# A change to a kernel

A Trainium2 kernel in raw Bass. Each change is traced through the code before it is run; then its result is given, and at the end why.

## The inputs

From the reference program:

~~~python
D_MODEL = 1024
BATCH = 1
SEQ = 2048
DEPTH = 1
CHUNK = 64
D_MIX = D_MODEL
HEAD_DIM = 64
NORM_EPS = 1e-6
RWKV_WIDTH = D_MIX // 2
RWKV_HEADS = RWKV_WIDTH // HEAD_DIM
DECAY_LORA = 32
ICLR_LORA = 32
GATE_LORA = 96
RWKV_COLS = 3 * RWKV_WIDTH + DECAY_LORA + ICLR_LORA + GATE_LORA
GN_EPS = 64e-5
ATT_WIDTH = D_MIX - RWKV_WIDTH
ATT_Q_HEADS = ATT_WIDTH // HEAD_DIM
ATT_KV_HEADS = 2
ATT_GROUP = ATT_Q_HEADS // ATT_KV_HEADS
WINDOW = 128
WINDOW_CHUNKS = WINDOW // CHUNK
KEY_BAND = WINDOW_CHUNKS * CHUNK
ATT_COLS = (ATT_Q_HEADS + 2 * ATT_KV_HEADS) * HEAD_DIM
IN_COLS = RWKV_COLS + ATT_COLS
REL_BUCKETS = 32
REL_MAX_DIST = 128
NEG_INF = -1e30
N_GROUPS = 4
EXPERTS_PER_GROUP = 8
N_EXPERTS = N_GROUPS * EXPERTS_PER_GROUP
TOP_K = 2
D_EXPERT = D_MODEL // 2
ROW_BLOCK = 128
kernel_name = "hybrid_rwkv7_swa_sink_hmoe_block"
~~~

## The kernel

This version passes the check below. Parts that the changes do not touch are left out, as marked.

~~~python
from contextlib import ExitStack
import numpy as np
import concourse.bass as bass
from concourse import mybir
F32 = mybir.dt.float32
I32 = mybir.dt.int32
U32 = mybir.dt.uint32
ALU = mybir.AluOpType
ACT = mybir.ActivationFunctionType
AX = mybir.AxisListType
D = 1024
T = 2048
P = 128
NT = T // P
KD = D // P
CHUNK = 64
HD = 64
C = 512
# ... lines 19 to 21 left out
LORA_G = 96
RW_COLS = 3 * C + LORA_WA + LORA_G
QH, KVH = 8, 2
# ... lines 25 to 29 left out
NG, EG, NE, FE = 4, 8, 32, 512
NR = NG + NE
LANES = 4
LR = P // LANES
# ... lines 34 to 36 left out
COLS_PER_TURN = 8
PIECES = 3
# ... lines 39 to 44 stand in the diff
               ("k_k", CC), ("k_a", CC), ("r_k", CC)):
    COLS[_n] = (_at, _at + _w)
    _at += _w
NCOLS = _at
# ... lines 49 to 53 left out
NROWS = _at
CONSTS = {}
# ... lines 56 to 62 stand in the diff
PK = {}
_at = 0
# ... lines 65 to 68 left out
NPK = _at
def shape_constants():
    k = np.zeros((P, NCONST), np.float32)
    j, t = np.arange(P)[:, None], np.arange(P)[None, :]
    def put(name, a):
        a0, a1 = CONSTS[name]
        k[:a.shape[0], a0:a1] = a
    put("ident", np.eye(P))
    put("scan", np.tile((np.arange(C) % CHUNK != 0)[None, :], (P, 1)))
# ... lines 78 to 80 left out
    put("level", np.concatenate([(jc // (2 * s) == tc // (2 * s)) & (jc // s % 2 == 0) & (tc // s % 2 == 1)
                                 for s in LEVELS], 1))
# ... lines 83 to 88 stand in the diff
    put("cand_e", (np.arange(P)[:, None] % NE) == np.arange(NE)[None])
    put("cand", np.stack([np.arange(P) // NE, np.arange(P) % NE, np.arange(P)], 1))
    put("iota_l", np.tile(np.arange(P)[None], (P, 1)))
# ... lines 92 to 99 left out
    onehot = (np.arange(32)[:, None, None] == bucket[None]).astype(np.float32)
# ... lines 101 to 118 left out
class Banks:
# ... lines 120 to 124 left out
        at = uses.index(use)
# ... lines 126 to 134 left out
    def wait_full(self, eng, bank, use, t):
        if isinstance(t, int) and t < 0:
            return
        self.sync.wait(eng, f"{self.prefix}{bank}_full", self._nth(bank, use, t) + 1)
    def free(self, ins, bank):
        ins.then_inc(self.sync[f"{self.prefix}{bank}_free"], 1)
    def wait_read(self, eng, bank, use, t):
        if isinstance(t, int) and t < 0:
            return
        self.sync.wait(eng, f"{self.prefix}{bank}_free", self._nth(bank, use, t) + 1)
class Arena:
    def __init__(self, tensor, at=0):
        self.tensor, self.at = tensor, at
    def take(self, width):
        a = self.tensor[:, self.at:self.at + width]
        self.at += width
        return a
def split(ap, a):
    return ap.rearrange("p (a b) -> p a b", a=a)
def per_channel(col, n):
    p, k = col.shape
# ... lines 156 to 235 stand in the diff
            for name in ("raw", "qkv1", "Pm", "kT"):
# ... lines 237 to 241 left out
        def _(dve):
# ... lines 243 to 273 stand in the diff
    B = Banks(S, "a", USES1, nt, ahead=("xT", "r", "k", "v", "lora", "q", "kv"))
    bank = {b: ps[i] for b, i in BANK1.items()}
    k, col, row, pk = V["k"], V["col"], V["row"], V["pk"]
    ident = k("ident")
    heads4 = lambda h: (64 * (h % 2), h // 2)
    ORDER = (("xT", 1), ("x", 2), ("lora1", 0), ("kk", 0), ("att1", 0), ("in_r1", 1), ("in_r2", 1), ("ew1", 0),
# ... lines 280 to 285 left out
    def run(eng, steps):
        def tile(t, parity, front=True, back=True):
            for name, ahead in ORDER:
                if (front if ahead else back) and name in steps:
                    steps[name](t + ahead, (parity + ahead) % 2)
        tile(-1, 1, back=False)
        for t in range(nt - 1):
            tile(t, t % 2)
        tile(nt - 1, 1, front=False)
    with nc.Block() as block:
        @block.sync
        def _(sp):
            def load_x(n, b):
# ... lines 299 to 301 left out
                sp.dma_start(V["x"], dram["x"][bass.ds(n * P, P), :]).then_inc(S["x"], 16)
            def store(t, b):
# ... lines 304 to 306 left out
                sp.dma_start(dram["mid"][bass.ds(t, 1)].rearrange("a p n -> (a p) n"), V["pk_all"]).then_inc(S["stored"], 16)
                if isinstance(t, int) and t == nt - 2:
                    B.wait_full(sp, "A1", "kv", nt - 1)
                    sp.wait_ge(S["stored"], 16 * (nt - 1))
# ... lines 311 to 317 stand in the diff
            run(sp, {"x": load_x, "out": store})
# ... lines 319 to 599 left out
        def _(dve):
# ... lines 601 to 638 left out
                dve.tensor_tensor(split(V["kk"], CC), fk, per_channel(col("k_k"), P), ALU.mult).then_inc(S["kkr"], 1)
# ... lines 640 to 649 left out
                B.free(dve.scalar_tensor_tensor(V["kk"], V["kk"], -1.0, bank["C0"][:, :], ALU.mult, ALU.mult), "C0")
# ... lines 651 to 663 left out
                dve.tensor_tensor(q4(AR[:, :, 0, :]), V["kk"].rearrange("p (c q n) -> p c q n", c=CC, q=2),
                                  Pb[:, :, 0:64].rearrange("p (c q) n -> p c q n", q=2), ALU.mult)
# ... lines 666 to 699 left out
                        dve.tensor_copy(V["bias_v"][0:64, :, 0:64], V["bias_first"][0:64])
# ... lines 701 to 707 left out
            def att5(t, b):
# ... lines 709 to 714 left out
                dve.tensor_tensor(split(pk["ya"], QH), split(bank["C2"][:, :], QH), per_channel(V["den"], HD), ALU.mult).then_inc(S["ya"], 1)
# ... lines 716 to 719 left out
def views(nc, ctx):
    total = 53200
    arena = ctx.enter_context(nc.sbuf_tensor("arena", [P, total], F32))
    V = {}
# ... lines 724 to 726 left out
        V[name] = a.take(w)
# ... lines 728 to 731 left out
    for name in ("s1", "b1"):
        V[name] = a.take(KD)
# ... lines 734 to 739 stand in the diff
    V["bias_first"] = split(a.take(QH * 64), QH)
    V["rksel"] = split(a.take(2 * CC), CC)
# ... lines 742 to 746 left out
        V[name] = a.take(w)
# ... lines 748 to 756 left out
        V[name] = a.take(w)
# ... lines 758 to 761 left out
    V["pk"] = {n: V["pk_all"][:, lo:hi] for n, (lo, hi) in PK.items()}
    V["pk"]["AR_v"] = V["pk"]["AR"].rearrange("p (c e n) -> p c e n", c=CC, e=2)
# ... lines 764 to 774 stand in the diff
_LV = range(1, len(LEVELS))
USES2 = {"Z0": ("M", *(f"z{l}" for l in _LV), "G", "U0", "U1"),
# ... lines 777 to 782 left out
def views2(V, arena, total):
    a = Arena(arena, V["base_end"])
    for name, w in (("w_out", KD * D), ("w_router", KD * NR), ("gt1", D), ("pk0", NPK), ("pk1", NPK), ("MT", 4 * CHUNK * H),
                    ("XX", 2 * C), ("Z", C), *((f"ET{l}", C) for l in _LV), ("G", C), ("U0", C),
                    ("WT", C), ("U", C), ("Stmp", C // 2), ("mu", 8), ("var", 8), ("rsy", 8), ("yc", C), ("sqy", C),
# ... lines 788 to 794 stand in the diff
    for n in ("w_out", "w_router", "yT", "h2T"):
        W[n] = split(W[n], KD)
    for n in ("MT", "Z", *(f"ET{l}" for l in _LV)):
# ... lines 798 to 803 stand in the diff
        pk["AR"] = pk["AR"].rearrange("p (c e n) -> p c e n", c=CC, e=2)
        W["pk"].append(pk)
    for n in ("i8", "ei8"):
        W[n] = W[n].bitcast(U32)
    return W
def pass2(nc, S, ps, V, W, ins, dram, nt):
    B = Banks(S, "b", USES2, nt, ahead=sum((USES2[b] for b in ("Z0", "Z1", "X0", "X1", "YE")), ()))
    bank = {b: ps[i] for b, i in BANK2.items()}
    k, row = V["k"], V["row"]
    ident, level = k("ident"), split(k("level"), len(LEVELS))
    MT, XX, Z, ET = W["MT"], W["XX"], W["Z"], W["ET"]
    X, XT = (lambda rows, h: XX[rows, h // 4, 0, CHUNK * (h % 4):CHUNK * (h % 4) + CHUNK],
             lambda rows, h: XX[rows, h // 4, 1, CHUNK * (h % 4):CHUNK * (h % 4) + CHUNK])
    St = split(V["S"], CC)
    half = lambda h: (64 * (h % 2), h // 2)
# ... lines 819 to 830 stand in the diff
        def tile(t, parity, lo=-1, hi=2):
            for name, ahead in ORDER:
                if lo <= ahead <= hi and name in steps:
                    steps[name](t + ahead, (parity + ahead) % 2)
        tile(-2, 0, lo=2)
        tile(-1, 1, lo=1)
        tile(0, 0, lo=0)
        for t in range(1, nt - 2):
            tile(t, t % 2)
        tile(nt - 2, 0, hi=1)
        tile(nt - 1, 1, hi=0)
        tile(nt, 0, hi=-1)
    with nc.Block() as block:
        @block.sync
        def _(sp):
            def load(n, b):
                B.wait_full(sp, "O0", "yT", n - 2)
                if not isinstance(n, int) or n >= 2:
                    load_pack(sp, S, W, dram, n, b)
                if isinstance(n, int) and n == 0:
                    sp.dma_start(W["w_out"], ins["w_out"].rearrange("(k p) n -> p k n", p=P)).then_inc(S["w_out"], 16)
                fill = NB - FULL_BLOCKS
                if nt == NT:
                    for i in range(fill // NT):
                        sp.dma_start(dram["y"][bass.ds((n * (fill // NT) + FULL_BLOCKS + i) * P, P), :],
                                     V["consts"][:, 0:D]).then_inc(S["y_fill"], 16)
            def residual(t, b):
                S.wait(sp, "x1_out", 16 * t)
                S.wait(sp, "xn2", t)
                sp.dma_start(W["x1"], dram["x"][bass.ds(t * P, P), :]).then_inc(S["xres"], 16)
            def store_x1(t, b):
                S.wait(sp, "x1", t + 1)
                sp.dma_start(dram["x1"][bass.ds(t * P, P), :], W["x1"]).then_inc(S["x1_out"], 16)
# ... lines 864 to 870 stand in the diff
                sp.wait_ge(S["y_fill"], 16 * (NB - FULL_BLOCKS))
        @block.tensor
        def _(pe):
            def wait_pack(n, b):
                S.wait(pe, f"pack{b}", 16 * (n // 2) + 16 if isinstance(n, int) else 8 * (n - b) + 16)
            def M(g):
                def go(n, b):
                    wait_pack(n, b)
                    pk = W["pk"][b]
                    for name in M_BANKS[g]:
                        B.wait_free(pe, name, "M", n)
# ... lines 882 to 909 left out
            def Zl(l):
                def go(n, b):
                    if l > 1:
                        S.wait(pe, "et", 4 * n + l - 1)
                    for g in range(2):
                        if l == 1:
                            S.wait(pe, "et1", 2 * n + g + 1)
                        B.wait_read(pe, f"X{g}", f"x{l - 1}" if l > 1 else "t0", n)
                        B.wait_free(pe, f"Z{g}", f"z{l}", n)
                        blocks(f"Z{g}", lambda rows, h: ET[l][rows, h, :], X, range(4 * g, 4 * g + 4))
                return go
            def Xl(l):
                def go(n, b):
                    for g in range(2):
                        heads = range(4 * g, 4 * g + 4)
                        B.wait_read(pe, f"Z{g}", f"z{l}", n)
                        B.wait_free(pe, f"X{g}", f"x{l}", n)
                        if l < last:
                            blocks(f"X{g}", XT, lambda rows, h: Z[rows, h, :], heads, last=False)
                        blocks(f"X{g}", lambda rows, h: Z[rows, h, :], XT, heads, at=256, first=(l == last))
                return go
# ... lines 931 to 963 left out
            def scan(q, part):
# ... lines 965 to 1012 left out
                                    B.full(mm, name)
# ... lines 1014 to 1019 stand in the diff
                        S.wait(pe, "yr", t + 1)
# ... lines 1021 to 1023 left out
            def o(n0, kk):
                def go(t, b):
# ... lines 1026 to 1032 stand in the diff
                                   start=(kk == 0), stop=(kk == KD - 1))
                    if kk == KD - 1:
                        B.full(mm, name)
                return go
            def h2T(t, b):
# ... lines 1038 to 1044 left out
            def route(t, b):
                B.wait_read(pe, "O1", "hT", t)
                B.wait_free(pe, "O0", "rl", t)
                for kk in range(KD):
# ... lines 1049 to 1055 stand in the diff
                     "route": route})
        @block.scalar
        def _(act):
            def x2(n, b):
                for g in range(2):
                    B.wait_full(act, f"X{g}", "t0", n)
                    B.free(act.activation(XX[:, g, 0, :], bank[f"X{g}"][:, 0:256], ACT.Copy), f"X{g}")
            def Xl(l):
                o = 1 if l == last else 0
                def go(n, b):
                    for g in range(2):
                        B.wait_full(act, f"X{g}", f"x{l}", n)
                        B.free(act.activation(XX[:, g, o:, :], split(bank[f"X{g}"][:, 256 * o:], 2 - o), ACT.Copy), f"X{g}")
                return go
            def Wg(n, b):
                B.wait_full(act, "Z0", "G", n)
                B.free(act.activation(W["G"], bank["Z0"][:, :], ACT.Copy), "Z0")
            def Wt(n, b):
                for q in range(2):
                    B.wait_full(act, f"X{q}", "WT", n)
# ... lines 1076 to 1079 left out
            def yT(t, b):
                for i, name in ((1, "O1"), (0, "O0")):
                    B.wait_full(act, name, "yT", t)
                    B.free(act.activation(W["yT"][:, 4 * i:4 * i + 4, :], split(bank[name][:, :], 4), ACT.Copy), name)
            def norm2(t, b):
# ... lines 1085 to 1090 stand in the diff
                                       scale=V["s2"][:, c:c + 1], bias=V["b2"][:, c:c + 1])
                B.free(a, "O0")
            def pick(t, b):
# ... lines 1094 to 1100 left out
        def _(pool):
# ... lines 1102 to 1106 left out
            def M(g):
                def go(n, b):
                    S.wait(pool, "xt2", 2 * n + g + 1)
                    hd = slice(4 * g, 4 * g + 4)
                    pool.tensor_tensor(ET[1][:, hd, :], MT[:, hd, 0:CHUNK], level[:, 1:2, :].to_broadcast([P, 4, CHUNK]),
                                       ALU.mult).then_inc(S["et1"], 1)
                return go
# ... lines 1114 to 1127 left out
        def _(dve):
            def M(g):
                def go(n, b):
                    for e, name in enumerate(M_BANKS[g]):
                        B.wait_full(dve, name, "M", n)
                        B.free(dve.tensor_tensor(MT.rearrange("p (c e) n -> p c e n", e=2)[:, 2 * g:2 * g + 2, e, :],
                                                 split(bank[name][:, :], 2),
                                                 k("mmask").unsqueeze(1).to_broadcast([P, 2, 4 * CHUNK]), ALU.mult), name)
                    dve.drain()
                    hd = slice(4 * g, 4 * g + 4)
                    xt = split(XX[:, g, 1, :], 4)
                    dve.tensor_tensor(xt, MT[:, hd, 0:CHUNK], level[:, 0:1, :].to_broadcast([P, 4, CHUNK]), ALU.mult)
                    dve.drain()
                    dve.tensor_tensor(xt, xt, k("ident64").unsqueeze(1).to_broadcast([P, 4, CHUNK]),
                                      ALU.add).then_inc(S["xt2"], 1)
                return go
            def Zl(l):
                def go(n, b):
                    for g in range(2):
                        B.wait_full(dve, f"Z{g}", f"z{l}", n)
                        B.free(dve.tensor_tensor(Z[:, 4 * g:4 * g + 4, :], split(bank[f"Z{g}"][:, 0:256], 4),
                                                 k("ident64").unsqueeze(1).to_broadcast([P, 4, CHUNK]), ALU.add), f"Z{g}")
                return go
# ... lines 1151 to 1153 left out
            def scan(q):
                rows = slice(64 * q, 64 * q + 64)
                def go(n, b):
                    if q == 0:
                        dve.drain()
                    for e in range(2):
                        B.wait_full(dve, f"Z{e}", f"U{q}", n)
                        B.free(dve.tensor_tensor(by_head(W["U"])[rows, :, e, :], split(bank[f"Z{e}"][rows, 0:256], CC),
                                                 by_head(W["U0"])[rows, :, e, :], ALU.add), f"Z{e}")
                    B.wait_full(dve, "X1", f"D{q}", n)
                    B.free(dve.tensor_tensor(W["Stmp"], V["S"], bank["X1"][:, 0:256], ALU.add), "X1")
                    dve.drain()
                    pc = W["pk"][b]["PC"].rearrange("p (c q) -> p c q", q=2)[:, :, q:q + 1].to_broadcast([P, CC, HD])
                    dve.tensor_tensor(St, split(W["Stmp"], CC), pc, ALU.mult).then_inc(S["state"], 1)
                return go
            def mean(t, b):
# ... lines 1170 to 1181 left out
                dve.engine_nop().then_inc(S["yc"], 1)
# ... lines 1183 to 1187 left out
            def gn1(t, b):
# ... lines 1189 to 1194 left out
            def gn2(t, b):
# ... lines 1196 to 1198 left out
                dve.drain()
# ... lines 1200 to 1207 stand in the diff
                    B.free(dve.tensor_tensor(W["tmp"][:, cols], bank[f"O{n0}"][:, :], W["gt1"][:, cols], ALU.mult), f"O{n0}")
# ... lines 1209 to 1213 left out
            def h2T(t, b):
                B.wait_full(dve, "O1", "hT", t)
                for c in range(4, KD):
                    i = dve.tensor_scalar(W["h2T"][:, c, :], bank["O1"][:, P * (c - 4):P * (c - 4) + P],
                                          V["s2"][:, c:c + 1], V["b2"][:, c:c + 1], ALU.mult, ALU.add)
                B.free(i, "O1")
            def ss2(t, b):
                S.wait(dve, "ss2", t + 1)
                dve.tensor_scalar(W["ms2"], W["ss2"], 1.0 / D, 1e-6, ALU.mult, ALU.add).then_inc(S["ms2"], 1)
            def norm2(t, b):
# ... lines 1224 to 1227 left out
            def route(t, b):
# ... lines 1229 to 1248 left out
            def weigh(t, b):
# ... lines 1250 to 1265 left out
                dve.tensor_tensor(W["ohs"][:, at], W["oh0"][:, at], W["oh1"][:, at], ALU.add)
                dve.drain()
# ... lines 1268 to 1276 stand in the diff
FLIGHT = 4
DUMP = LANES * SLOT - 2 * PIECE
def views3(V, arena, total):
    W = {}
# ... lines 1281 to 1284 left out
        W[name] = a.take(w)
# ... lines 1286 to 1294 left out
        W[name] = W[name].bitcast(U32)
    for name in ("row_tok", "need", "load", "nblk"):
        W[name] = W[name].bitcast(I32)
    a = Arena(arena, V["base_end"])
    for name in ("oh0", "oh1", "ohs", "pre"):
        W[name] = V["2" + name]
# ... lines 1301 to 1303 left out
        W[name] = a.take(w)
    for name in ("cnt", "nbi", "eb", "pstart"):
        W[name] = a.take(NE)
    W["first_n"] = a.take(2 * NE)
    for name in ("destf", "desti", "lo", "hi", "lane"):
        W[name] = a.take(2 * NT)
    for name in ("qf", "qi", "q2", "q3", "nq", "qend", "jq", "seg_at", "seg_end", "live", "start", "key", "apart", "at0",
                 "wait0"):
        W[name] = a.take(1)
    W["an"], W["less"] = a.take(2), a.take(3)
    for name in ("nbi", "desti", "lo", "hi", "qi", "needi"):
        W[name] = W[name].bitcast(I32)
# ... lines 1316 to 1320 left out
def experts(nc, S, ps, V, W, ins, dram):
# ... lines 1322 to 1324 left out
    ident = k("ident")
    bank = dict(zip(("HA", "HB", "HT", "X0", "X1", "Y0", "Y1"), ps))
    xT, hT, h = split(W["xT"], KD), split(W["hT"], FE // P), W["h"]
    rows = [slice(LR * j, LR * j + LR) for j in range(LANES)]
    slot = [W["slots"][:, SLOT * j:SLOT * j + SLOT] for j in range(LANES)]
    FH = FE // 2
    with nc.Block() as block:
# ... lines 1332 to 1465 left out
        def _(dve):
# ... lines 1467 to 1488 left out
            do(dve.tensor_tensor(te(W["ohs"]), te(ps[0][:, :]), W["pstart"].unsqueeze(1).to_broadcast([P, NT, NE]), ALU.add))
            for c in range(2):
                dve.tensor_tensor(W[f"oh{c}"], W[f"oh{c}"], W["ohs"], ALU.mult)
# ... lines 1492 to 1497 left out
            dve.tensor_scalar(W["lo"], W["desti"], LR - 1, None, ALU.bitwise_and)
            do(dve.tensor_scalar(W["hi"], W["desti"], 5, None, ALU.arith_shift_right))
# ... lines 1500 to 1543 left out
            do(dve.tensor_copy(W["at"][0:1, 1:], ps[3][0:1, 0:NB]))
# ... lines 1545 to 1570 left out
            dve.tensor_copy(W["load"][0:1, 0:NLOAD], ps[4][0:1, 0:NLOAD])
            dve.tensor_copy(W["load"][0:1, 2 * NLOAD:], after)
# ... lines 1573 to 1575 left out
            dve.tensor_tensor(W["load"][0:1, NLOAD:2 * NLOAD], to, W["spare"][0:1, :], ALU.add).then_inc(S["tables"], 1)
# ... lines 1577 to 1581 left out
                dve.tensor_tensor(hi, k("iota_l")[:, 0:NB + 1].unsqueeze(1).to_broadcast([P, COLS_PER_TURN, NB + 1]),
                                  per_channel(W["hif"][:, cols], NB + 1), ALU.is_equal)
                dve.tensor_tensor(lo, k("iota_l").unsqueeze(1).to_broadcast([P, COLS_PER_TURN, P]),
                                  per_channel(W["lof"][:, cols], P), ALU.is_equal)
# ... lines 1586 to 1592 left out
            with dve.Fori(0, NB) as b:
                with dve.If(b < nblk):
                    for g, name in enumerate(("HA", "HB")):
                        cols = slice(FH * g, FH * g + FH)
# ... lines 1597 to 1607 left out
def combine(nc, S, V, W, dram):
    buf = [{n: W["flight"][:, D * (4 * b + i):D * (4 * b + i) + D] for i, n in enumerate(("y0", "y1", "sum", "res"))}
           for b in range(FLIGHT)]
    def run(eng, step):
        for t in range(FLIGHT):
            step(t, t)
        with eng.Fori(1, NT // FLIGHT - 1) as u:
            for b in range(FLIGHT):
                step(FLIGHT * u + b, b)
        for t in range(NT - FLIGHT, NT):
            step(t, t % FLIGHT)
# ... lines 1619 to 1625 stand in the diff
            for r in range(2):
                sp.wait_ge(S[f"piece{r}"], 8 * NLOAD + 16)
        @block.gpsimd
        def _(pool):
            def step(t, b):
                S.wait(pool, "summed", t - FLIGHT + 1)
                S.wait(pool, "rows_of", t + 1)
                pool.sem_inc(S["pool_passed"], 1)
                for c in range(2):
                    pool.indirect_dma_start(buf[b][f"y{c}"], None, dram["y"],
                                            bass.IndirectOffsetOnAxis(ap=W["rows_of"][b][:, c:c + 1],
                                                                      axis=0)).then_inc(S[f"y_in{b}"], 16)
            run(pool, step)
        @block.vector
        def _(dve):
            def rows_of(t, b):
                dve.tensor_copy(W["rows_of"][b], W["dest"][:, bass.ds(2 * t, 2)]).then_inc(S["rows_of"], 1)
            def step(t, b):
                m = buf[b]
                S.wait(dve, f"y_in{b}", 8 * (t - b) + 32)
                S.wait(dve, f"stored_out{b}", 4 * (t - b))
                dve.tensor_scalar(m["sum"], m["y0"], V["top_w"][:, bass.ds(2 * t, 1)], None, ALU.mult)
                dve.drain()
                dve.scalar_tensor_tensor(m["sum"], m["y1"], V["top_w"][:, bass.ds(2 * t + 1, 1)], m["sum"], ALU.mult,
                                         ALU.add)
                dve.drain()
                dve.tensor_tensor(m["sum"], m["sum"], W["gt2"], ALU.mult)
                dve.drain()
                dve.tensor_tensor(m["res"], m["sum"], W["x1"][:, bass.ds(D * t, D)], ALU.add).then_inc(S["summed"], 1)
                if not isinstance(t, int) or t < NT - FLIGHT:
                    rows_of(t + FLIGHT, b)
            for t in range(FLIGHT):
                rows_of(t, t)
            dve.wait_ge(S["gt2"], 16)
# ... lines 1660 to 1662 left out
        def _(act):
            def step(t, b):
                S.wait(act, "summed", t + 1)
                act.dma_start(dram["out"][bass.ds(t * P, P), :], buf[b]["res"]).then_inc(S[f"stored_out{b}"], 16)
            run(act, step)
            for b in range(FLIGHT):
                act.wait_ge(S[f"stored_out{b}"], 4 * NT)
def program(nc, ins, out, nt=NT, stages=9):
    with ExitStack() as ctx:
        S = Sync(nc, ctx)
# ... lines 1673 to 1679 stand in the diff
        W = views2(V, arena, total)
# ... lines 1681 to 1685 left out
        W = views3(V, arena, total)
# ... lines 1687 to 1693 left out
def host_arrays(inputs):
    a = {n: np.asarray(v) for n, v in inputs.items()}
    cols = np.zeros((P, NCOLS), np.float32)
    def col(name, v):
        v = v.reshape(-1)
        lo, hi = COLS[name]
        cols[:, lo:hi] = v.reshape(hi - lo, P).T
# ... lines 1701 to 1706 left out
    rows = np.concatenate([a[n].reshape(-1) for n in ("rwkv_ln_w", "rwkv_ln_b", "q_norm_g", "k_norm_g", "attn_sinks",
                                                      "router_grp_b", "router_exp_b")])[None, :]
    b = a["ada_b"].reshape(6, D)
# ... lines 1710 to 1716 stand in the diff
def kernel(**inputs):
# ... lines 1718 to 1721 left out
    ins = {n: nc.dram_tensor(n, v.shape, mybir.dt.from_np(v.dtype), kind="ExternalInput").ap() for n, v in arrays.items()}
# ... lines 1723 to 1726 left out
~~~

## The check

Each version is built for the chip and then run in the instruction-level simulator with its race detector on. The run must end, and the outputs must be finite and agree with the reference within bounds. A version can fail by a data race, a semaphore race, a deadlock, NaN or inf, wrong values, a read of memory that it has not written, or a refusal by the build. The simulator fills memory that was never written with NaN and refuses most reads of bytes that still belong to an earlier tile.

## Change 1, to the kernel above

~~~diff
--- before.py
+++ after.py
@@ -39,6 +39,10 @@
 PIECE = 4096
 NLOAD = PIECES * (NE + LANES)
 LEVELS = (1, 2, 4, 8, 16, 32)
+ADA_PIECES = (0, 1, 2, 3, 4, 5, 6, 7, 8, 9, 10, 11)
+MOD1 = 4
+MOD_COLS = {0: ("b1", 0), 1: ("b1", 4), 2: ("s1", 0), 3: ("s1", 4), 6: ("b2", 0), 7: ("b2", 4), 8: ("s2", 0), 9: ("s2", 4)}
+MOD_GATES = {4: ("gt1", 0), 5: ("gt1", 512), 10: ("gt2", 0), 11: ("gt2", 512)}
 COLS = {}
 _at = 0
 for _n, _w in (("c", KD), ("ada_b", 48), ("n1g", KD), ("n2g", KD), ("mix", NF), ("w0", CC), ("a0", CC),
@@ -56,7 +60,7 @@
 _at = 0
 for _n, _w in (("ident", P), ("scan", C), ("mmask", 4 * CHUNK), ("level", len(LEVELS) * CHUNK), ("ident64", CHUNK), ("headsel", 2),
                ("before", P), ("ones", P), ("iota_e", NE), ("group_e", NE), ("cand_e", NE),
-               ("cand", 3), ("iota_l", P), ("token", NT), ("sel8", C)):
+               ("cand", 3), ("iota_l", P), ("token", NT), ("sel8", C), ("every32", P)):
     CONSTS[_n] = (_at, _at + _w)
     _at += _w
 NCONST = _at
@@ -83,6 +87,7 @@
     put("ident64", jc == tc)
     put("headsel", (np.arange(P)[:, None] // HD) == np.arange(2)[None, :])
     put("before", j < t)
+    put("every32", np.broadcast_to(j % LR == 0, (P, P)))
     put("ones", np.ones((P, P)))
     put("iota_e", np.tile(np.arange(NE)[None], (P, 1)))
     put("group_e", np.tile(np.arange(NE)[None] // EG, (P, 1)))
@@ -156,80 +161,68 @@
     return col.unsqueeze(2).to_broadcast([p, k, n])
 def setup(nc, S, ps, V, ins, dram):
     ada = V["ada_slots"]
-    pieces = [0, 1, 2, 3, 6, 7, 8, 9, 4, 5, 10, 11]
-    ada_v = ins["ada_w"].rearrange("(k p) n -> p k n", p=P)
     w_in_v = ins["w_in"].rearrange("(k p) n -> p k n", p=P)
     col = V["col"]
-    ident = V["k"]("ident")
     nb = 2 * CHUNK * CHUNK // 512
     with nc.Block() as block:
         @block.sync
         def _(sp):
-            sp.dma_start(V["cols"], ins["cols"]).then_inc(S["params"], 16)
-            sp.dma_start(V["rows"], ins["rows"].to_broadcast([P, NROWS])).then_inc(S["params"], 16)
-            sp.dma_start(V["rel_bias"][0:32, :], ins["rel_bias"]).then_inc(S["params"], 16)
-            sp.dma_start(V["consts"], ins["consts"]).then_inc(S["params"], 16)
-            sp.wait_ge(S["params"], 64)
+            sp.dma_start(V["cols"], ins["cols"]).then_inc(S["cols"], 16)
+            sp.dma_start(V["rel_bias"][0:32, :], ins["rel_bias"]).then_inc(S["onehot"], 16)
             sp.dma_start(V["onehot"][0:32, :], ins["onehot"]).then_inc(S["onehot"], 16)
-            for n, piece in enumerate(pieces):
+            for n in range(MOD1):
                 if n >= 2:
                     sp.wait_ge(S["ada_used"], n - 1)
-                sp.dma_start(ada[n % 2], ada_v[:, :, 512 * piece:512 * piece + 512]).then_inc(S[f"ada_in{n % 2}"], 16)
-                if n >= 2 and n - 2 < KD:
-                    sp.dma_start(V["w_in"][:, n - 2, :], w_in_v[:, n - 2, :]).then_inc(S["w_in"], 16)
-                if n == 6:
-                    sp.wait_ge(S["bias_mm"], nb)
-                    sp.wait_ge(S["bias_copied"], nb)
-                    sp.dma_start(dram["bias"], V["bias_sb"][0:QH, :]).then_inc(S["bias_out"], 16)
-                    sp.dma_start(V["gt"], ins["gate_b"].to_broadcast([P, 2 * D])).then_inc(S["gate_b"], 16)
-            back = dram["bias"].rearrange("h (i j) -> i h j", i=CHUNK)
-            sp.wait_ge(S["bias_out"], 16)
-            sp.wait_ge(S["bias_fill"], 1)
-            for dst, lo, hi in ((V["bias_first"][0:64], 0, 64), (V["bias_v"][0:64, :, 64:128], 64, 128),
-                                (V["bias_v"][64:128, :, 64:192], 0, 128)):
-                sp.dma_start(dst, back[:, :, lo:hi]).then_inc(S["bias_in"], 16)
-            sp.dma_start(V["w2"][0:32, :], ins["w2"]).then_inc(S["params"], 16)
-            sp.dma_start(V["w2"][32:64, :], ins["a2"]).then_inc(S["params"], 16)
-            sp.dma_start(V["g2"][0:LORA_G, :], ins["g2"]).then_inc(S["params"], 16)
-            sp.wait_ge(S["rows_done"], 1)
-            sp.dma_start(dram["gates"], V["gt"]).then_inc(S["gates_out"], 16)
-            sp.wait_ge(S["gates_out"], 16)
+                load_ada(sp, S, ada, ins, n)
+                if n == 0:
+                    sp.dma_start(V["consts"], ins["consts"]).then_inc(S["params"], 16)
+            for kk in range(KD):
+                sp.dma_start(V["w_in"][:, kk, :], w_in_v[:, kk, :]).then_inc(S["w_in"], 16)
+            sp.wait_ge(S["w_in"], 16 * KD)
+            sp.wait_ge(S["params"], 80)
             sp.wait_ge(S["bias_in"], 48)
-            sp.wait_ge(S["w_in"], 16 * KD)
-            sp.wait_ge(S["params"], 112)
         @block.scalar
         def _(act):
-            act.wait_ge(S["params"], 64)
+            act.dma_start(V["rows"], ins["rows"].to_broadcast([P, NROWS])).then_inc(S["params"], 16)
+            act.dma_start(V["w2"][0:32, :], ins["w2"]).then_inc(S["params"], 16)
+            act.dma_start(V["w2"][32:64, :], ins["a2"]).then_inc(S["params"], 16)
+            act.dma_start(V["g2"][0:LORA_G, :], ins["g2"]).then_inc(S["params"], 16)
+            act.wait_ge(S["cols"], 16)
             act.activation(V["csig"], col("c"), ACT.Sigmoid).then_inc(S["csig"], 1)
             for i in range(nb):
                 act.wait_ge(S["bias_mm"], i + 1)
                 act.activation(V["bias_sb"][0:QH, 512 * i:512 * i + 512], ps[i % 2][0:QH, :],
                                ACT.Copy).then_inc(S["bias_copied"], 1)
+            act.wait_ge(S["bias_copied"], nb)
+            act.dma_start(dram["bias"], V["bias_sb"][0:QH, :]).then_inc(S["bias_out"], 16)
+            back = dram["bias"].rearrange("h (i j) -> i h j", i=CHUNK)
+            act.wait_ge(S["bias_fill"], 1)
+            act.wait_ge(S["bias_out"], 16)
+            for dst, lo, hi in ((V["bias_first"][0:64], 0, 64), (V["bias_v"][0:64, :, 64:128], 64, 128),
+                                (V["bias_v"][64:128, :, 64:192], 0, 128)):
+                act.dma_start(dst, back[:, :, lo:hi]).then_inc(S["bias_in"], 16)
         @block.tensor
         def _(pe):
-            pe.wait_ge(S["onehot"], 16)
-            pe.wait_ge(S["cs"], 2)
+            pe.wait_ge(S["onehot"], 32)
             def bias(i):
                 if i >= 2:
                     pe.wait_ge(S["bias_copied"], i - 1)
                 pe.matmul(ps[i % 2][0:QH, :], V["rel_bias"][0:32, :], V["onehot"][0:32, 512 * i:512 * i + 512],
                           start=True, stop=True).then_inc(S["bias_mm"], 1)
-            for n in range(len(pieces)):
-                if n < 4:
-                    for i in range(4):
-                        bias(4 * n + i)
+            for n in range(MOD1):
+                for i in range(4):
+                    bias(4 * n + i)
+                if n == 0:
+                    pe.wait_ge(S["cs"], 2)
+                    pe.wait_ge(S["params"], 16)
                 pe.wait_ge(S[f"ada_in{n % 2}"], 16 * (n // 2 + 1))
-                if n >= 3:
-                    pe.wait_ge(S["mod_read"], n - 2)
-                for k in range(KD):
-                    mm = pe.matmul(ps[2 + n % 3][:, :], V["cs_rows"][:, k, :], ada[n % 2][:, k, :],
-                                   start=(k == 0), stop=(k == KD - 1))
-                mm.then_inc(S["ada_used"], 1)
-                if 1 <= n <= 8:
-                    pe.wait_ge(S["mod_read"], n)
-                    for i in range(4):
-                        tp = pe.transpose(ps[5 + n % 3][:, P * i:P * i + P], V["mod"][n % 2][:, P * i:P * i + P], ident)
-                    tp.then_inc(S["mod_T"], 1)
+                if n >= 2:
+                    pe.wait_ge(S["mod_read"], n - 1)
+                mod_rows(pe, ps[2 + n % 2], V["cs32"], ada[n % 2]).then_inc(S["ada_used"], 1)
+                pe.wait_ge(S["mod_read"], n + 1)
+                if n >= 2:
+                    pe.wait_ge(S["mod_added"], n - 1)
+                mod_cols(pe, ps[4 + n % 2], V["mod"][n % 2], V["k"]("every32")).then_inc(S["mod_T"], 1)
         @block.gpsimd
         def _(pool):
             pool.memset(V["bias"], NEG).then_inc(S["bias_fill"], 1)
@@ -243,31 +236,35 @@
             dve.wait_ge(S["csig"], 1)
             dve.tensor_tensor(V["cs"], V["csig"], col("c"), ALU.mult).then_inc(S["cs"], 1)
             dve.drain()
-            dve.tensor_copy(V["cs_rows"], per_channel(V["cs"], P)).then_inc(S["cs"], 1)
+            dve.tensor_copy(V["cs32"], per_channel(V["cs"], LR)).then_inc(S["cs"], 1)
+            dve.tensor_scalar(V["omka"], col("k_a"), -1.0, 1.0, ALU.mult, ALU.add)
+            for n in range(MOD1):
+                dve.wait_ge(S["ada_used"], n + 1)
+                dve.tensor_copy(V["mod"][n % 2], ps[2 + n % 2][:, :]).then_inc(S["mod_read"], 1)
+                dve.wait_ge(S["mod_T"], n + 1)
+                add_cols(dve, V, n, ps[4 + n % 2]).then_inc(S["mod_added"], 1)
             dve.tensor_tensor(V["rksel"], per_channel(col("r_k"), 2),
                               V["k"]("headsel").unsqueeze(1).to_broadcast([P, CC, 2]), ALU.mult)
-            dve.tensor_scalar(V["omka"], col("k_a"), -1.0, 1.0, ALU.mult, ALU.add)
-            ab = COLS["ada_b"][0]
-            for n in range(len(pieces) + 1):
-                if n < 8:
-                    dve.wait_ge(S["ada_used"], n + 1)
-                    dve.tensor_copy(V["mod"][(n + 1) % 2], ps[2 + n % 3][:, :]).then_inc(S["mod_read"], 1)
-                elif n < len(pieces):
-                    dve.wait_ge(S["ada_used"], n + 1)
-                    dve.wait_ge(S["gate_b"], 16)
-                    cols = slice(512 * (n - 8), 512 * (n - 8) + 512)
-                    dve.tensor_tensor(V["gt"][:, cols], ps[2 + n % 3][:, :], V["gt"][:, cols], ALU.add).then_inc(
-                        S["mod_read"], 1)
-                if 1 <= n <= 8:
-                    dve.wait_ge(S["mod_T"], n)
-                    name, b0 = (("b1", 0), ("s1", 8), ("b2", 24), ("s2", 32))[(n - 1) // 2]
-                    at = 4 * ((n - 1) % 2)
-                    dve.tensor_tensor(V[name][:, at:at + 4].unsqueeze(2), split(ps[5 + n % 3][:, :], 4)[:, :, 0:1],
-                                      V["cols"][:, ab + b0 + at:ab + b0 + at + 4].unsqueeze(2), ALU.add)
             dve.drain()
-            for s, g in (("s1", "n1g"), ("s2", "n2g")):
-                dve.scalar_tensor_tensor(V[s], V[s], 1.0, col(g), ALU.add, ALU.mult)
-            dve.engine_nop().then_inc(S["rows_done"], 1)
+            dve.scalar_tensor_tensor(V["s1"], V["s1"], 1.0, col("n1g"), ALU.add, ALU.mult)
+def load_ada(eng, S, slots, ins, n):
+    eng.dma_start(slots[n % 2].rearrange("p k n -> p (k n)"), ins["ada"][n]).then_inc(S[f"ada_in{n % 2}"], 16)
+def mod_rows(pe, out, cs32, piece):
+    for kk in range(KD // LANES):
+        for j in range(LANES):
+            c = LANES * kk + j
+            mm = pe.matmul(out[LR * j:LR * j + LR, :], cs32[:, c, :], piece[:, c, :], start=(kk == 0),
+                           stop=(kk == KD // LANES - 1))
+    return mm
+def mod_cols(pe, out, rows, every32):
+    for i in range(4):
+        mm = pe.matmul(out[:, 4 * i:4 * i + 4], rows[:, P * i:P * i + P], every32[:, 0:4], start=True, stop=True)
+    return mm
+def add_cols(dve, V, n, sums):
+    name, at = MOD_COLS[n]
+    lo = COLS["ada_b"][0] + 4 * ADA_PIECES[n]
+    return dve.tensor_tensor(V[name][:, at:at + 4].unsqueeze(2), split(sums[:, 0:16], 4)[:, :, 0:1],
+                             V["cols"][:, lo:lo + 4].unsqueeze(2), ALU.add)
 def load_pack(eng, S, W, dram, n, b):
     eng.dma_start(W[f"pk{b}"], dram["mid"][bass.ds(n, 1)].rearrange("a p n -> (a p) n")).then_inc(S[f"pack{b}"], 16)
 def pass1(nc, S, ps, V, W, ins, dram, nt):
@@ -311,7 +308,7 @@
                     for n in range(2):
                         load_pack(sp, S, W, dram, n, n)
                     sp.dma_start(W["w_router"], ins["w_router"].rearrange("(k p) n -> p k n", p=P)).then_inc(S["w_out"], 16)
-                    sp.dma_start(W["gt1"], dram["gates"][:, 0:D]).then_inc(S["w_out"], 16)
+                    sp.dma_start(W["gt1"], ins["gate_b"][:, 0:D].to_broadcast([P, D])).then_inc(S["gate_b"], 16)
             load_x(0, 0)
             sp.dma_start(dram["xn2"][T:T + 1, :].rearrange("o (a n) -> (o a) n", a=4),
                          V["S"][0:4, :]).then_inc(S["zero_row"], 16)
@@ -734,6 +731,7 @@
     V["omka"] = a.take(CC)
     V["minus_half"] = a.take(10)
     V["S"] = a.take(CC * HD)
+    V["cs32"] = split(a.take(KD * LR), KD)
     V["base_end"] = a.at
     V["bias"] = a.take(QH * KEYS)
     V["bias_v"] = split(V["bias"], QH)
@@ -764,11 +762,10 @@
     assert a.at <= total, a.at
     s = Arena(arena, tail)
     V["ada_slots"] = [split(s.take(KD * 512), KD) for _ in range(2)]
-    for name, w in (("csig", KD), ("cs", KD), ("cs_rows", KD * P), ("gt", 2 * D), ("onehot", 2 * CHUNK * CHUNK),
+    for name, w in (("csig", KD), ("cs", KD), ("onehot", 2 * CHUNK * CHUNK),
                     ("rel_bias", QH), ("mod0", 512), ("mod1", 512)):
         V[name] = s.take(w)
     assert s.at <= total, s.at
-    V["cs_rows"] = split(V["cs_rows"], KD)
     V["mod"] = [V["mod0"], V["mod1"]]
     V["bias_sb"] = V["onehot"]
     return V, arena, total
@@ -788,7 +785,8 @@
                     ("vb", C), ("yT", D), ("tmp", D), ("x1", D), ("xn2", D), ("h2T", D), ("junk2", D), ("ss2", 1),
                     ("ms2", 1), ("rs2", 1), ("g8", 8), ("m8", 8), ("i8", 8), ("gid", 1), ("ngm", 1), ("ge", 4), ("gs", 1),
                     ("ex", NE), ("eq", NE), ("off", NE), ("e8", 8), ("ei8", 8), ("dd", 1), ("de", 1), ("w0_", 1),
-                    ("oh0", NT * NE), ("oh1", NT * NE), ("ohs", NT * NE), ("pre", (NT + 1) * NE)):
+                    ("oh0", NT * NE), ("oh1", NT * NE), ("ohs", NT * NE), ("pre", (NT + 1) * NE),
+                    ("ada0", KD * 512), ("ada1", KD * 512), ("mod0", 512), ("mod1", 512), ("gt2", D)):
         V["2" + name] = a.take(w)
     assert a.at <= total, a.at
     W = {n[1:]: v for n, v in V.items() if n[0] == "2"}
@@ -798,6 +796,8 @@
         W[n] = split(W[n], H)
     W["XX"] = W["XX"].rearrange("p (g o n) -> p g o n", g=2, o=2)
     W["ET"] = {l: W[f"ET{l}"] for l in _LV}
+    W["ada"] = [split(W[f"ada{i}"], KD) for i in range(2)]
+    W["mod"] = [W["mod0"], W["mod1"]]
     W["pk"] = []
     for b in range(2):
         pk = {n: W[f"pk{b}"][:, lo:hi] for n, (lo, hi) in PK.items()}
@@ -819,12 +819,17 @@
     hs = lambda h: slice(HD * h, HD * h + HD)
     by_head = lambda ap: ap.rearrange("p (c e n) -> p c e n", c=CC, e=2)
     M_BANKS = (("Z0", "Z1"), ("X0", "X1"))
+    MODS = len(ADA_PIECES) - MOD1
+    def once(step):
+        return lambda n, b: step() if isinstance(n, int) and n == 0 else None
+    def mods(step):
+        return {f"mod{i}": once(lambda i=i: step(i)) for i in range(MODS + 1)}
     chunk = [slice(CHUNK * q, CHUNK * q + CHUNK) for q in range(2)]
     last = len(LEVELS) - 1
-    ORDER = (("Z2", 1), ("ss2", -1), ("X2", 1), ("Z3", 1), ("norm2", -1), ("X3", 1), ("h2T", -1), ("Z4", 1), ("h2", -1),
-             ("X4", 1), ("route", -1), ("Z5", 1), ("gn1", 0), ("X5", 1), ("gn2", 0), ("Wg", 1), ("Yv", 1), ("Wt", 1),
-             ("Wi", 1), ("yT", 0), ("load", 2), ("S0a", 1), ("o0", 0), ("o1", 0), ("S0b", 1), ("pick", -1), ("o2", 0),
-             ("o3", 0), ("S1a", 1), ("o4", 0), ("o5", 0), ("S1b", 1), ("Ma", 2), ("Mb", 2), ("mean", 1), ("o6", 0),
+    ORDER = (("Z2", 1), ("ss2", -1), ("X2", 1), ("mod0", 1), ("Z3", 1), ("norm2", -1), ("X3", 1), ("mod1", 1), ("h2T", -1), ("Z4", 1), ("h2", -1),
+             ("X4", 1), ("mod2", 1), ("route", -1), ("Z5", 1), ("gn1", 0), ("X5", 1), ("mod3", 1), ("gn2", 0), ("Wg", 1), ("Yv", 1), ("Wt", 1),
+             ("Wi", 1), ("mod4", 1), ("yT", 0), ("load", 2), ("S0a", 1), ("mod5", 1), ("o0", 0), ("o1", 0), ("S0b", 1), ("mod6", 1), ("pick", -1), ("o2", 0),
+             ("o3", 0), ("S1a", 1), ("mod7", 1), ("o4", 0), ("o5", 0), ("S1b", 1), ("mod8", 1), ("Ma", 2), ("Mb", 2), ("mean", 1), ("o6", 0),
              ("o7", 0), ("o8", 0), ("o9", 0), ("o10", 0), ("o11", 0), ("o12", 0), ("o13", 0), ("o14", 0), ("o15", 0),
              ("weigh", -1), ("res0", 0), ("x2", 2), ("nrm", 1), ("Z1", 2), ("var", 1), ("res1", 0), ("X1", 2), ("sq2", 0))
     def run(eng, steps):
@@ -864,7 +869,18 @@
             def store_xn2(t, b):
                 S.wait(sp, "xn2", t + 1)
                 sp.dma_start(dram["xn2"][bass.ds(t * P, P), :], W["xn2"]).then_inc(S["xn2_out"], 16)
-            run(sp, {"load": load, "yT": residual, "res1": store_x1, "norm2": store_xn2})
+            def mod(i):
+                if i + 2 < MODS:
+                    sp.wait_ge(S["ada_used"], MOD1 + i + 1)
+                    load_ada(sp, S, W["ada"], ins, MOD1 + i + 2)
+                if i == MODS:
+                    sp.wait_ge(S["mod_added"], MOD1 + MODS)
+                    sp.dma_start(dram["gates"], W["gt2"]).then_inc(S["gates_out"], 16)
+            for n in range(2):
+                load_ada(sp, S, W["ada"], ins, MOD1 + n)
+            sp.dma_start(W["gt2"], ins["gate_b"][:, D:].to_broadcast([P, D])).then_inc(S["gate_b"], 16)
+            run(sp, {**mods(mod), "load": load, "yT": residual, "res1": store_x1, "norm2": store_xn2})
+            sp.wait_ge(S["gates_out"], 16)
             sp.wait_ge(S["xn2_out"], 16 * nt)
             sp.wait_ge(S["x1_out"], 16 * nt)
             if nt == NT:
@@ -1014,6 +1030,8 @@
                 return (products, update)[part]
             def yT(t, b):
                 pk = W["pk"][b]
+                if isinstance(t, int) and t == 0:
+                    pe.wait_ge(S["mod_added"], MOD1 + MODS)
                 for name, src in (("O1", pk["ya"]), ("O0", W["yc"])):
                     B.wait_free(pe, name, "yT", t)
                     if name == "O0":
@@ -1026,7 +1044,7 @@
                     name = f"O{n0}"
                     if kk == 0:
                         if isinstance(t, int) and t == 0 and n0 == 0:
-                            pe.wait_ge(S["w_out"], 48)
+                            pe.wait_ge(S["w_out"], 32)
                         for other in ("O0", "O1"):
                             B.wait_read(pe, other, "yT", t)
                     mm = pe.matmul(bank[name][:, :], W["yT"][:, kk, :], W["w_out"][:, kk, 512 * n0:512 * n0 + 512],
@@ -1049,7 +1067,22 @@
                     mm = pe.matmul(bank["O0"][:, 0:NR], W["h2T"][:, kk, :], W["w_router"][:, kk, :],
                                    start=(kk == 0), stop=(kk == KD - 1))
                 B.full(mm, "O0")
-            run(pe, {"Ma": M(0), "Mb": M(1), "x2": x2, **{f"Z{l}": Zl(l) for l in _LV}, **{f"X{l}": Xl(l) for l in _LV},
+            def mod(i):
+                n = MOD1 + i
+                if i < MODS:
+                    pe.wait_ge(S[f"ada_in{n % 2}"], 16 * (n // 2 + 1))
+                    pe.wait_ge(S["mod_read"], n)
+                    mod_rows(pe, bank["O0"], V["cs32"], W["ada"][n % 2]).then_inc(S["ada_used"], 1)
+                if i >= 1:
+                    rows = W["mod"][(n - 1) % 2]
+                    pe.wait_ge(S["mod_read"], n)
+                    pe.wait_ge(S["mod_added"], n - 1)
+                    if n - 1 in MOD_COLS:
+                        mm = mod_cols(pe, bank["O1"], rows, k("every32"))
+                    else:
+                        mm = pe.matmul(bank["O1"][:, :], k("every32"), rows, start=True, stop=True)
+                    mm.then_inc(S["mod_T"], 1)
+            run(pe, {**mods(mod), "Ma": M(0), "Mb": M(1), "x2": x2, **{f"Z{l}": Zl(l) for l in _LV}, **{f"X{l}": Xl(l) for l in _LV},
                      "Wg": Wg, "Wt": Wt, "Wi": Wi, "Yv": Yv,
                      **{f"S{q}{'ab'[part]}": scan(q, part) for q in range(2) for part in range(2)}, "yT": yT,
                      **{f"o{8 * n0 + kk}": o(n0, kk) for n0 in range(2) for kk in range(KD)}, "h2T": h2T,
@@ -1085,6 +1118,8 @@
                 S.wait(act, "x1", t + 1)
                 act.activation(W["junk2"], W["x1"], ACT.Square, accum_out=W["ss2"]).then_inc(S["ss2"], 1)
             def h2T(t, b):
+                if isinstance(t, int) and t == 0:
+                    act.wait_ge(S["mod2"], 1)
                 B.wait_full(act, "O0", "hT", t)
                 for c in range(4):
                     a = act.activation(W["h2T"][:, c, :], bank["O0"][:, P * c:P * c + P], ACT.Identity,
@@ -1200,8 +1235,6 @@
                 dve.tensor_tensor(W["yc"], W["yc"], W["pk"][b]["gate"], ALU.mult).then_inc(S["yr"], 1)
             def res(n0):
                 def go(t, b):
-                    if isinstance(t, int) and t == 0 and n0 == 0:
-                        dve.wait_ge(S["w_out"], 48)
                     S.wait(dve, "xres", 16 * t + 16)
                     cols = slice(512 * n0, 512 * n0 + 512)
                     B.wait_full(dve, f"O{n0}", "o", t)
@@ -1268,9 +1301,28 @@
                 dve.tensor_tensor(W["pre"][:, after], W["pre"][:, at], W["ohs"][:, at], ALU.add)
                 dve.tensor_copy(V["top_w"][:, bass.ds(2 * t, 1)], W["w0_"])
                 dve.tensor_tensor(V["top_w"][:, bass.ds(2 * t + 1, 1)], W["w0_"], W["de"], ALU.mult)
+            def mod(i):
+                n = MOD1 + i
+                if i < MODS:
+                    dve.wait_ge(S["ada_used"], n + 1)
+                    dve.tensor_copy(W["mod"][n % 2], bank["O0"][:, :]).then_inc(S["mod_read"], 1)
+                if i >= 1:
+                    dve.wait_ge(S["mod_T"], n)
+                    if n - 1 in MOD_COLS:
+                        add = add_cols(dve, V, n - 1, bank["O1"])
+                    else:
+                        name, at = MOD_GATES[n - 1]
+                        if i == 1:
+                            dve.wait_ge(S["gate_b"], 32)
+                        g = W[name][:, at:at + 512]
+                        add = dve.tensor_tensor(g, g, bank["O1"][:, :], ALU.add)
+                    add.then_inc(S["mod_added"], 1)
+                if i == MODS:
+                    dve.drain()
+                    dve.scalar_tensor_tensor(V["s2"], V["s2"], 1.0, V["col"]("n2g"), ALU.add, ALU.mult).then_inc(S["mod2"], 1)
             dve.memset(W["pre"][:, 0:NE], 0.0)
             dve.wait_ge(S["g8_fill"], 1)
-            run(dve, {"Ma": M(0), "Mb": M(1), **{f"Z{l}": Zl(l) for l in _LV}, "Wi": Wstep, "S0a": scan(0),
+            run(dve, {**mods(mod), "Ma": M(0), "Mb": M(1), **{f"Z{l}": Zl(l) for l in _LV}, "Wi": Wstep, "S0a": scan(0),
                       "S1a": scan(1), "mean": mean, "var": var, "gn1": gn1, "gn2": gn2, "res0": res(0), "res1": res(1), "ss2": ss2,
                       "norm2": norm2, "h2": h2T, "route": route, "pick": pick, "weigh": weigh})
 SLOT = PIECES * PIECE
@@ -1619,7 +1671,7 @@
     with nc.Block() as block:
         @block.sync
         def _(sp):
-            sp.dma_start(W["gt2"], dram["gates"][:, D:2 * D]).then_inc(S["gt2"], 16)
+            sp.dma_start(W["gt2"], dram["gates"]).then_inc(S["gt2"], 16)
             sp.dma_start(split(W["x1"], NT), dram["x1"].rearrange("(t p) n -> p t n", p=P)).then_inc(S["x1_in"], 16)
             sp.wait_ge(S["gt2"], 16)
             sp.wait_ge(S["x1_in"], 16)
@@ -1673,7 +1725,7 @@
         ps = [ctx.enter_context(nc.psum_tensor(f"ps{i}", [P, 512], F32)) for i in range(8)]
         V, arena, total = views(nc, ctx)
         scratch = lambda n, shape, dt=F32: nc.dram_tensor(n, shape, dt, kind="Internal").ap()
-        dram = {"x": ins["x"], "gates": scratch("gates", [P, 2 * D]), "bias": scratch("bias", [QH, 2 * CHUNK * CHUNK]), "mid": scratch("mid", [NT, P, NPK]),
+        dram = {"x": ins["x"], "gates": scratch("gates", [P, D]), "bias": scratch("bias", [QH, 2 * CHUNK * CHUNK]), "mid": scratch("mid", [NT, P, NPK]),
                 "x1": scratch("x1", [T, D]), "xn2": scratch("xn2", [T + 1, D]),
                 "y": scratch("y", [NB * P, D]), "out": out}
         setup(nc, S, ps, V, ins, dram)
@@ -1710,7 +1762,7 @@
     consts, onehot = shape_constants()
     return {"x": a["x"].reshape(T, D), "cols": cols, "rows": rows, "consts": consts, "onehot": onehot,
             "gate_b": np.concatenate([b[2], b[5]])[None, :],
-            "ada_w": a["ada_w"][0], "w_in": a["w_in"][0], "w2": a["rwkv_w2"][0], "a2": a["rwkv_a2"][0],
+            "ada": a["ada_w"][0].reshape(KD, P, 12, 512).transpose(2, 1, 0, 3).reshape(12, P, KD * 512), "w_in": a["w_in"][0], "w2": a["rwkv_w2"][0], "a2": a["rwkv_a2"][0],
             "g2": a["rwkv_g2"][0], "rel_bias": a["rel_bias"], "w_out": a["w_out"][0],
             "w_router": np.concatenate([a["router_grp_w"][0], a["router_exp_w"][0]], 1),
             "wex": expert_pieces(a["exp_w1"][0], a["exp_w3"][0], a["exp_w2"][0])}
~~~

### Trace

1. The hunks in order.
   - Constants: `ADA_PIECES`, `MOD1`, `MOD_COLS`, `MOD_GATES`; a new const column block `every32`, 128 wide, and its `put`.
   - Setup, SP: `cols` on its own semaphore, `rel_bias` and `onehot` on `onehot`, four ada pieces, consts on `params`, then `w_in`.
   - Setup, ACT: `rows`, `w2`, `a2`, `g2` on `params`, then the bias round trip.
   - Setup, PE: new `mod_rows` into banks 2 and 3, `mod_cols` into 4 and 5, waits on `params` and `mod_added`.
   - Setup, DVE: `cs32`, the mod loop, `rksel` and `omka`. New helper functions.
   - Pass 1: `gt1` is loaded from `gate_b` on semaphore `gate_b`.
   - Views: `cs32` in the base, `cs_rows` and `gt` gone. views2: `ada0/1`, `mod0/1`, `gt2`.
   - Pass 2: steps mod0 to mod8 on SP, PE and DVE with banks O0 and O1; `w_out` wait 32; wait `mod2` on ACT; the DVE wait of 48 is gone.
   - Combine, program, host arrays: `gates` is [P, D], `ada` is pre-laid out.

2. Layout of `ada`. Host: `reshape(KD, P, 12, 512).transpose(2,1,0,3)` gives [piece, p, k, n], flattened to 4096 per partition. `load_ada` writes `slots[n % 2]` viewed as (k n), so `piece[:, c, :]` is channel block c. `ADA_PIECES` is the identity, so gt1 is pieces 4 and 5 (columns 2048 to 3071, `b[2]`) and gt2 is 10 and 11 (`b[5]`). s1 is 2 and 3, b2 is 6 and 7, s2 is 8 and 9. The bias offset is 4n, for example n=6 gives 24, matching the old `("b2", 24)`.

3. Do the four interleaved groups of `mod_rows` clear each other? Lane j writes partitions 32j to 32j+31 of one bank, with start at kk==0, c = 4kk + j: c = 0..3 first, 4..7 second. The Trainium skill's page on PSUM says that a start clears the bank only over the quadrants written, and each lane owns one quadrant. The groups stay independent. Each lane holds a quarter of the sum.

4. Is the quarter sum completed? `every32[j, t]` is 1 where j % 32 == 0, so rows 0, 32, 64 and 96 are added. `mod_cols` gives rowsᵀ @ every32[:, 0:4], and `add_cols` reads column 0 of each four. For a gate, every32ᵀ @ rows puts the total on all 128 partitions. The four start/stop matmuls of `mod_cols` accumulate nothing across each other. Values and shapes agree.

5. Setup handshakes. PE n=0: `ada_in0` 16, rows into bank 2, `ada_used` 1. DVE copies to mod0, `mod_read` 1. PE waits `mod_read` 1, writes bank 4, `mod_T` 1. DVE adds, `mod_added` 1. n=2: SP waits `ada_used` 1 before refilling slot 0; PE waits `mod_read` 1, then 3, then `mod_added` 1 before bank 4 is reused. n=3 is the same with slot 1 and bank 5. DVE overwrites mod0 at n=2 after having waited on `mod_T` 1. No cycle.

6. Who orders the consts for the first `mod_cols`? That matmul reads `V["k"]("every32")`, written by `sp.dma_start(V["consts"], ins["consts"]).then_inc(S["params"], 16)`. PE has `pe.wait_ge(S["params"], 16)`. The increments on `params` are consts 16, rows 16, w2 16, a2 16 and g2 16, total 80. The last four are issued at once by ACT with no wait in front. So the value 16 can be met by rows alone, by w2 alone, or by increments of several DMAs together; the Trainium skill's page on DMA says that engines add their +1s separately, and that DMAs sharing a semaphore can fill each other's count.

7. Does another wait close it? `ada_in0` 16 belongs to the ada load issued before consts. The same page says that DMAs from one queue are not ordered in completion, and consts comes later anyway. `cs` 2 follows from `cols`; `mod_read` 1 follows from `ada_used`; `onehot` 32 covers `rel_bias` and `onehot`. None descends from the consts DMA. SP itself waits for 80 only at its end, and PE does not depend on that. The wait was 64 of 64 at the ACT before, covering all loads then issued. The suspicion stands: a partial wait on a shared semaphore.

8. DVE's `rksel` reads `headsel` from the same consts. In the printed lines it has a link through `mod_T`, hence through the same PE wait. `omka` and `add_cols` read only `cols`, which `csig` covers.

9. Pass 2, mods run at tile(-1), where n=0. PE mod0: n=4, `ada_in0` 48 (third load), `mod_read` 4, O0, `ada_used` 5. DVE: `mod_read` 5. SP mod0 waits `ada_used` 5 and loads piece 6. PE mod1: n=5, `mod_read` 5, O0 again, then mod0's rows into O1 with `mod_added` 4, `mod_T` 5. DVE mod1: `ada_used` 6, `mod_T` 5, `gate_b` 32, `mod_added` 5. Last, i=8: `mod_read` 12, `mod_added` 11, `mod_T` 12, `mod_added` 12. SP mod8 waits 12. PE `yT` at t=0 waits 12 before O0 and O1 enter their normal use. The order holds.

10. `gate_b` receives 16 in pass 1 and 16 in pass 2; 32 is the complete total, so it covers both gates. res0 at tile 0 follows mod1 on DVE, replacing the removed wait. `w_out` now has two DMAs and PE waits 32. ACT `h2T` waits `mod2`, which follows the s2 update and the b2 adds. SP waits `gates_out` before the block ends.

11. Space: views2 grows by 8192 + 1024 + 1024 = 10240 words and the base by 384. `NPK` and several widths are left out, so the total cannot be formed.

12. Weighing: the printed handshakes in pass 2 close, with the build's space unseen. The fault is in setup: five DMAs from two queues raise `params`, and PE proceeds at 16 meaning consts. It exists on every schedule, since the small ACT loads can meet the wait first. The forecast is that the detector objects to that wait as satisfiable by different increments; a plain data race on `every32` is the near alternative.

Verdict before the run: it fails with a semaphore race (chance of passing: 6 in 100).

### Result

The version failed with a semaphore race.

~~~text
SemaphoreRace: PE (I-131) waits for semaphore $103 s_params >= 16, which can be met by Activation (I-75) (incremented it to 16) and also by SP (I-56) (incremented it to 80): on hardware the wait may pass after either.
~~~

## Trying a fix

Step 6 found it: I-131 is PE's `pe.wait_ge(S["params"], 16)`, I-75 an ACT load that can reach 16, I-56 SP's consts load, which can bring `s_params` to 80. Consts needs its own semaphore; the four ACT loads keep `params`, total 64.

~~~diff
--- before.py
+++ after.py
@@ -176,9 +176,10 @@
                 load_ada(sp, S, ada, ins, n)
                 if n == 0:
-                    sp.dma_start(V["consts"], ins["consts"]).then_inc(S["params"], 16)
+                    sp.dma_start(V["consts"], ins["consts"]).then_inc(S["consts"], 16)
             for kk in range(KD):
                 sp.dma_start(V["w_in"][:, kk, :], w_in_v[:, kk, :]).then_inc(S["w_in"], 16)
             sp.wait_ge(S["w_in"], 16 * KD)
-            sp.wait_ge(S["params"], 80)
+            sp.wait_ge(S["params"], 64)
+            sp.wait_ge(S["consts"], 16)
             sp.wait_ge(S["bias_in"], 48)
         @block.scalar
@@ -215,5 +216,5 @@
                 if n == 0:
                     pe.wait_ge(S["cs"], 2)
-                    pe.wait_ge(S["params"], 16)
+                    pe.wait_ge(S["consts"], 16)
                 pe.wait_ge(S[f"ada_in{n % 2}"], 16 * (n // 2 + 1))
                 if n >= 2:
~~~

Only the consts load raises `consts`, so 16 means that `every32` has landed, and DVE's read of `headsel` follows through `mod_T`. The end wait of 64 counts all four ACT loads. The shared counts `onehot` 32, `gate_b` 32 and `w_out` 32 are full totals. Risks are a left-out wait on `params`, the early `w2` and `g2` loads overlapping scratch, and a second fault in pass 2. Chance of passing: 74 in 100.

The patched version passed the check.

The pass confirms that a semaphore of its own for consts cures the race; the patched version was not run on a chip. No overlap and no part of the change is given up. SP's added `sp.wait_ge(S["consts"], 16)` only keeps what the old end wait of 80 covered, and was not tested alone. The risks placed in left-out lines, another wait on `params` and an overlap with scratch, were guesses and did not show.

## Why change 1 failed

The deciding rule comes from the message: a wait must not be meetable by different increments. The Trainium skill's page on DMA agrees, since loads that share a semaphore can fill each other's count. Before the change, ACT waited for 64 when exactly four loads had been issued, and PE followed through `cs`. On a chip `every32` could be read before it lands, giving wrong modulation sums (not run).

The trace in hindsight. The forecast was right. Step 6 decided it: it counted five increments totalling 80 and found that a wait of 16 did not name the consts load. Step 7 tested `ada_in0`, `cs`, `mod_read` and `onehot` before PE's read and found none that descends from that load. Recounted, these hold: 80 for `params`, 48 for the third `ada_in0` load, and 10240 words of growth in `views2`. Step 11's growth of the base by 384 words is 256 for `cs32` and 128 for `every32`. The line that places the consts is left out, but pass 2 reads them while `views2` fills the arena from `base_end` on, so they belong in the base. The trace named no second fault, and the plain race on `every32` that step 12 held as near alternative is absent from the patched version. That version's pass also settles the space sum that step 11 left open.

To carry over. When loads share one semaphore, list every increment on it and check each wait for less than the total. An increment that the wait does not count is safe if it is ordered after the wait, or after the increments that the wait counts. If it is ordered after neither, give the awaited load a semaphore of its own or add that order.
